# A change to a kernel

A Trainium2 kernel in Tile. Each change is traced through the code before it is run; then its result is given, and at the end why.

## The inputs

From the reference program:

~~~python
D_MODEL = 2048
BATCH = 1
SEQ = 256
DEPTH = 1
RET_H = 4
RET_DK = 256
RET_DV = 256
RET_W = RET_H * RET_DK
HG_H = 8
HG_DK = 128
HG_DV = 128
HG_W = HG_H * HG_DK
CHUNK = 128
IN_SIZES = [RET_W] * 4 + [HG_W] * 4 + [D_MODEL] * 2
IN_COLS = sum(IN_SIZES)
D_FF = 5632
CONV_W = 3
ROPE_BASE = 10000.0
NORM_EPS = 1e-6
HEAD_EPS = 1e-5
kernel_name = "hybrid_retention_hgrn2_convffn_adaln"
_drawn_inputs = setup_inputs
def setup_inputs(seed: int = 0) -> dict:
    key = jax.random.key(seed)
    ks = jax.random.split(key, 20)
    f32 = jnp.float32
    L = DEPTH
    nrm = lambda k, shape, scale: jax.random.normal(k, shape, f32) * scale
    x = nrm(ks[0], (BATCH, SEQ, D_MODEL), 1.0)
    c = nrm(ks[1], (BATCH, D_MODEL), 1.0)
    offset = jax.random.randint(ks[2], (BATCH, 1), 0, 1024, dtype=jnp.int32)
    positions = offset + jnp.arange(SEQ, dtype=jnp.int32)[None, :]
    return {
        "x": x,
        "c": c,
        "positions": positions,
        "w_ada": nrm(ks[3], (L, D_MODEL, 6 * D_MODEL), D_MODEL ** -0.5),
        "b_ada": nrm(ks[4], (L, 6 * D_MODEL), 0.01),
        "g_norm1": 1.0 + nrm(ks[5], (L, D_MODEL), 0.01),
        "w_in": nrm(ks[6], (L, D_MODEL, IN_COLS), D_MODEL ** -0.5),
        "w_ret_o": nrm(ks[7], (L, RET_H * RET_DV, D_MODEL), (RET_H * RET_DV) ** -0.5),
        "w_hg_o": nrm(ks[8], (L, HG_H * HG_DV, D_MODEL), (HG_H * HG_DV) ** -0.5),
        "w_out": nrm(ks[9], (L, D_MODEL, D_MODEL), D_MODEL ** -0.5),
        "hg_lb": nrm(ks[10], (L + 1, HG_W), 1.0),
        "g_norm2": 1.0 + nrm(ks[11], (L, D_MODEL), 0.01),
        "w_up": nrm(ks[12], (L, D_MODEL, 2 * D_FF), D_MODEL ** -0.5),
        "conv_w": nrm(ks[13], (L, CONV_W, 2 * D_FF), CONV_W ** -0.5),
        "conv_b": nrm(ks[14], (L, 2 * D_FF), 0.01),
        "w_down": nrm(ks[15], (L, D_FF, D_MODEL), D_FF ** -0.5),
        "g_final": 1.0 + nrm(ks[16], (D_MODEL,), 0.01),
    }
def setup_inputs(seed=0):
    import zlib
    import numpy as np
    out = dict(_drawn_inputs(seed))
    spreads = {}
    factors = {'b_ada': 3.334,
     'g_norm1': 8.0,
     'hg_lb': 3.11,
     'g_norm2': 8.0,
     'conv_b': 8.0,
     'g_final': 5.79}
    for name, (base, spread) in spreads.items():
        noise = np.random.default_rng([zlib.crc32(name.encode()), seed]).standard_normal(out[name].shape)
        drawn = base * np.exp(spread * noise) if base else spread * noise
        out[name] = __import__('jax').numpy.asarray(drawn.astype(out[name].dtype))
    for name, factor in factors.items():
        out[name] = (out[name] * factor).astype(out[name].dtype)
    return out
~~~

## The kernel

This version passes the check below. Parts that the changes do not touch are left out, as marked.

~~~python
import math
from collections import deque
from contextlib import ExitStack
import numpy as np
import concourse.bass as bass
import concourse.tile as tile
from concourse import mybir
from concourse._compat import with_exitstack
from concourse.masks import make_identity
F32 = mybir.dt.float32
F32R = mybir.dt.float32r
I32 = mybir.dt.int32
AF = mybir.ActivationFunctionType
ALU = mybir.AluOpType
P = 128
D = 2048
T = 256
NT = T // P
KT = D // P
RH, RD = 4, 256
HH, HD = 8, 128
W1 = 1024
FF = 5632
FT = FF // P
# ... lines 25 to 31 stand in the diff
ROWS = (C_HI, C_HI + G, C_RV, C_RV + G)
GW = 2 * G
LEVELS = (64, 32, 16, 8, 4, 2, 1)
TWO_PI = 2.0 * math.pi
def _two_pi_parts():
    a = np.float32(6.28125)
    b = np.float32(round((TWO_PI - float(a)) * 2**18) / 2**18)
    c = np.float32(TWO_PI - float(a) - float(b))
    return float(a), float(b), float(c)
class Kernel:
    def __init__(self, ctx, tc, a):
        self.tc, self.nc, self.a = tc, tc.nc, a
        self.consts = ctx.enter_context(tc.tile_pool(name="consts", bufs=1))
        self.wp = ctx.enter_context(tc.tile_pool(name="wp", bufs=1))
        self.sb = ctx.enter_context(tc.tile_pool(name="sb", bufs=1))
        self.ps = ctx.enter_context(tc.tile_pool(name="ps", bufs=1, space=bass.MemoryType.PSUM))
        self.back = [deque(), deque()]
        self.rate = [0.0, 0.0]
        self.credit = [0.0, 0.0]
        self.n = 0
    def blk(self, shape, dtype=F32, name="b"):
        self.n += 1
        return self.sb.tile(shape, dtype, name=f"{name}_{self.n}", tag="k4", bufs=27)
    def s2(self, shape, dtype=F32, name="m"):
        self.n += 1
# ... lines 57 to 72 stand in the diff
    def pace(self, q, us, steps):
        self.rate[q] = us / steps
        self.credit[q] = 0.0
    def turn(self, q):
        try:
            return next(self.back[q][0])
        except StopIteration:
            self.back[q].popleft()
            return 0.0
    def pump(self, part=1.0):
        for q in (1, 0):
            if not self.back[q]:
                self.credit[q] = 0.0
# ... lines 86 to 92 stand in the diff
                self.turn(q)
    def load(self, src, m, w):
        self.n += 1
        raw = self.wp.tile([P, m, w], F32, name=f"raw_{self.n}", tag="raw", bufs=8)
        self.nc.sync.dma_start(out=raw, in_=src)
        return raw
    def split(self, raw, i, m):
        nc = self.nc
        w = raw.shape[2]
        self.n += 1
        wh = self.wp.tile([P, m, w], F32R, name=f"wh_{self.n}", tag="wh", bufs=4)
        wl = self.wp.tile([P, m, w], F32R, name=f"wl_{self.n}", tag="wl", bufs=4)
        nc.scalar.activation(wh, raw[:, i : i + m, :], AF.Copy)
        nc.vector.tensor_tensor(wl, raw[:, i : i + m, :], wh.bitcast(F32), ALU.subtract)
        return wh, wl
    def pieces(self, src, kts):
        for k in range(0, kts, 2):
            m = min(2, kts - k)
            raw = self.load(src[:, k : k + m, :], m, G)
            wh, wl = self.split(raw, 0, m)
            yield [(k + j, wh[:, j, :], wl[:, j, :]) for j in range(m)]
    def mm_rows(self, ps, act, wh, wl, first, last):
        nc = self.nc
# ... lines 116 to 148 stand in the diff
        make_identity(nc, self.ident)
        self.ones = c.tile([P, P], F32, name="ones")
        nc.vector.memset(self.ones, 1.0)
        self.eps1 = c.tile([P, 1], F32, name="eps1")
        nc.vector.memset(self.eps1, NORM_EPS)
        self.eps2 = c.tile([P, 1], F32, name="eps2")
        nc.vector.memset(self.eps2, HEAD_EPS)
        self.halfpi = c.tile([P, 1], F32, name="halfpi")
        nc.vector.memset(self.halfpi, math.pi / 2)
        self.sc = c.tile([P, D], F32, name="sc")
        for u in range(2):
            row = self.blk([1, GW], name="crow")
            nc.scalar.dma_start(out=row, in_=a["c"][:, u * GW : (u + 1) * GW])
            nc.scalar.activation(row, row, AF.Silu)
            nc.gpsimd.partition_broadcast(self.sc[:, u * GW : (u + 1) * GW], row)
    def small_loads(self):
        nc, a, c = self.nc, self.a, self.consts
        def ld(name, shape, dt=F32):
            t = c.tile(shape, dt, name=name)
            nc.gpsimd.dma_start(out=t, in_=a[name])
            return t
        self.badaT = ld("badaT", [P, 6, KT])
        self.gn1 = ld("gn1", [P, KT])
        self.gn2 = ld("gn2", [P, KT])
        self.gf = ld("gf", [P, KT])
# ... lines 174 to 177 left out
        self.convw = ld("convw", [P, 4, 2 * FT])
    def rstd(self, ss, n, eps, cols, name="rs"):
        nc = self.nc
        r = self.small([P, cols], name=name)
        nc.scalar.activation(r, ss, AF.Sqrt, bias=eps, scale=1.0 / n)
        nc.vector.reciprocal(r, r)
        return r
    def load_x(self):
        out = [self.blk([P, 4, T], name="xT") for _ in range(4)]
        for i in range(4):
            self.nc.sync.dma_start(out=out[i], in_=self.a["xT"][:, 4 * i : 4 * i + 4, :])
        return out
# ... lines 190 to 207 stand in the diff
        nc.vector.tensor_tensor(sq[0][:, :2, :], sq[0][:, :2, :], sq[0][:, 2:, :], ALU.add)
# ... lines 209 to 239 stand in the diff
    def trig(self):
        nc, c = self.nc, self.consts
        self.cos = c.tile([P, T], F32, name="cos")
        self.sin = c.tile([P, T], F32, name="sin")
        pos = self.s1([P, T], I32, name="pos")
        nc.gpsimd.dma_start(out=pos, in_=self.a["pos"].to_broadcast([P, T]))
        ang = self.s1([P, T], name="ang")
        n = self.s1([P, T], name="n")
        nc.vector.tensor_copy(ang, pos)
        nc.vector.tensor_scalar(ang, ang, self.freq, None, ALU.mult)
        magic = 12582912.0
        nc.vector.tensor_scalar(n, ang, 1.0 / TWO_PI, magic, ALU.mult, ALU.add)
        nc.vector.tensor_scalar(n, n, magic, None, ALU.subtract)
        yield 1.0
        for part in _two_pi_parts():
            nc.vector.scalar_tensor_tensor(ang, n, -part, ang, ALU.mult, ALU.add)
# ... lines 256 to 258 left out
        nc.scalar.activation(self.cos, n, AF.Sin, bias=self.halfpi, scale=-1.0)
        yield 1.3
    def lower_bound(self):
        nc, c = self.nc, self.consts
        self.lb = c.tile([P, HH], F32, name="lb")
        self.lb1 = c.tile([P, HH], F32, name="lb1")
        m = self.small([P, HH], name="lbm", bufs=1)
        e = self.small([P, 2, HH], name="lbe", bufs=1)
        nc.vector.tensor_tensor(m, self.lbT[:, 0, :], self.lbT[:, 1, :], ALU.max)
        for i in range(2):
            nc.vector.tensor_tensor(e[:, i, :], self.lbT[:, i, :], m, ALU.subtract)
        nc.scalar.activation(e, e, AF.Exp)
        nc.vector.tensor_tensor(m, e[:, 0, :], e[:, 1, :], ALU.add)
        nc.vector.reciprocal(m, m)
        nc.vector.tensor_tensor(self.lb, e[:, 0, :], m, ALU.mult)
        nc.vector.tensor_scalar(self.lb1, self.lb, -1.0, 1.0, ALU.mult, ALU.add)
        yield 1.0
    def to_T(self, src, b):
        ps = self.po()
        for j in range(2):
# ... lines 279 to 320 stand in the diff
        for h in range(4):
            nc.tensor.matmul(ps[:, h * P : (h + 1) * P], lhsT=ke[:, h, :], rhs=qe[:, h, :], start=True, stop=True)
        a01 = self.s2([P, 4, P], name="a01")
        nc.scalar.activation(a01, ps.rearrange("p (h t) -> p h t", h=4), AF.Copy)
        for c in range(2):
            ps = self.po()
            for h in range(4):
                nc.tensor.matmul(ps[:, h * P : (h + 1) * P], lhsT=k[:, h, c * P : (c + 1) * P], rhs=q[:, h, c * P : (c + 1) * P], start=True, stop=True)
            nc.vector.copy_predicated(at[:, :, c * P : (c + 1) * P], self.dmask[:, None, :].to_broadcast([P, 4, P]), ps.rearrange("p (h t) -> p h t", h=4))
            yield 0.7
        kt = self.blk([P, 4, T], name="kt")
        nc.gpsimd.memset(kt, 0.0)
        for lev, n in enumerate(LEVELS):
            def halves(z):
                return z.rearrange("p h (b n) -> p (h b) n", n=2 * n)
            bb, qq, kk, kd = halves(b), halves(q), halves(k), halves(kt)
            e = halves(self.blk([P, 4, T], name="e"))
# ... lines 338 to 346 stand in the diff
                nc.vector.tensor_tensor(kd[:, :, :n], e[:, :, :n], kk[:, :, :n], ALU.mult)
            yield 1.2
            ps = self.po()
            for h in range(4):
# ... lines 351 to 361 stand in the diff
            for h in range(4):
                cols = slice(h * P, (h + 1) * P)
                nc.tensor.matmul(ps[:, cols], lhsT=at[:, h, t * P : (t + 1) * P], rhs=v[:, t, cols], start=True, stop=t == 0)
                if t == 1:
                    nc.tensor.matmul(ps[:, cols], lhsT=a01[:, h, :], rhs=v[:, 0, cols], start=False, stop=True)
            ss = self.small([P, 4], name="ssh")
            sq = self.s2([P, P], name="sqh")
# ... lines 369 to 376 stand in the diff
        tmp = self.blk([P, 4, T], name="rtmp")
        cos, sin = (z[:, None, :].to_broadcast([P, 4, T]) for z in (self.cos, self.sin))
        nc.vector.tensor_tensor(tmp, src, sin, ALU.mult)
        yield 1.1
        nc.vector.tensor_tensor(src, src, cos, ALU.mult)
        yield 1.1
        s, t = (z.rearrange("p (h u) t -> p h u t", u=2) for z in (src, tmp))
# ... lines 384 to 390 stand in the diff
        qT, kT = rq, rk
        st = self.blk([P, 2, 3 * P], name="st")
        decay = self.blk([P, 2, 3 * P], name="decay")
        nc.gpsimd.dma_start(out=decay, in_=self.a["decay"][:, 2 * hb : 2 * hb + 2, :])
        for h in range(2):
            ps = self.po()
            for u in range(2):
                nc.tensor.matmul(ps[:, :T], lhsT=kT[:, 2 * h + u, :P], rhs=qT[:, 2 * h + u, :], start=u == 0, stop=u == 1)
            for u in range(2):
                nc.tensor.matmul(ps[:, T : 3 * P], lhsT=kT[:, 2 * h + u, P:], rhs=qT[:, 2 * h + u, P:], start=u == 0, stop=u == 1)
            nc.vector.tensor_tensor(st[:, h, :], ps[:, : 3 * P], decay[:, h, :], ALU.mult)
            yield 0.5
        o = self.blk([P, NT, G], name="or")
        for t in range(NT):
            ps = self.po()
            st6 = self.small([P, 2, 6], name="st6")
            mv = self.small([P, 2, 2], name="mv")
            for h in range(2):
                cols = slice(h * RD, (h + 1) * RD)
                if t == 0:
                    nc.tensor.matmul(ps[:, cols], lhsT=st[:, h, :P], rhs=v[:, 0, cols], start=True, stop=True)
                else:
                    nc.tensor.matmul(ps[:, cols], lhsT=st[:, h, P:T], rhs=v[:, 0, cols], start=True, stop=False)
                    nc.tensor.matmul(ps[:, cols], lhsT=st[:, h, T:], rhs=v[:, 1, cols], start=False, stop=True)
            for h in range(2):
                nc.vector.bn_stats(st6[:, h, :], ps[:, h * RD : (h + 1) * RD])
                nc.vector.bn_aggr(mv[:, h, :], st6[:, h, :])
            r = self.rstd(mv[:, :, 1], 1, self.eps2, 2, name="rsr")
            nb = self.small([P, 2], name="nb")
            nc.vector.scalar_tensor_tensor(nb, mv[:, :, 0], -1.0, r, ALU.mult, ALU.mult)
            for h in range(2):
                cols = slice(h * RD, (h + 1) * RD)
                nc.scalar.activation(o[:, t, cols], ps[:, cols], AF.Identity, bias=nb[:, h : h + 1], scale=r[:, h : h + 1])
# ... lines 424 to 438 stand in the diff
    def run(self):
        nc, a = self.nc, self.a
        c = self.consts
        self.gate = {}
        self.constants()
        self.norm_x()
        self.small_loads()
        s1 = c.tile([P, KT], F32, name="s1")
        t1 = c.tile([P, KT], F32, name="t1")
        self.sc2 = c.tile([P, KT], F32, name="sc2")
# ... lines 449 to 560 stand in the diff
        for i in range(FT // 2):
            if i % 2 == 0:
                gT.append(self.blk([P, 4, T], name="gT"))
            self.up_group(i, h2T, gT)
        h2T = None
        self.down(gT, x1, g2)
    def squares(self, x, sqs, add):
        for u in range(2):
            sq = self.s2([P, 2, T], name="sq")
            self.nc.scalar.activation(sq, x[:, 2 * u : 2 * u + 2, :], AF.Square)
            if add and sqs:
                self.nc.vector.tensor_tensor(sqs[0], sqs[0], sq, ALU.add)
            else:
                sqs.append(sq)
# ... lines 575 to 585 stand in the diff
            for kt, wh, wl in step:
                act = h2T[kt // 2][:, kt % 2, :]
                for j in range(4):
                    cs = slice(j * P, (j + 1) * P)
                    nc.tensor.matmul(ps[j], lhsT=wh[:, cs], rhs=act, start=kt == 0, stop=False)
                    nc.tensor.matmul(ps[j][:, :T], lhsT=wl[:, cs], rhs=act[:, :T], start=False, stop=kt == KT - 1)
            self.pump(len(step) / 2)
        us = []
        for j in range(4):
            ct = 2 * i + j if j < 2 else FT + 2 * i + j - 2
            y = self.s1([P, T], name="uy")
            u = self.s1([P, T], name="u")
            nc.scalar.activation(y, ps[j][:, T:], AF.Copy)
            nc.vector.tensor_tensor(y, y, ps[j][:, :T], ALU.add)
            w = [self.convw[:, n, ct : ct + 1] for n in range(4)]
            nc.scalar.activation(u, y, AF.Identity, bias=w[3], scale=w[2])
            nc.vector.scalar_tensor_tensor(u[:, 1:], y[:, : T - 1], w[1], u[:, 1:], ALU.mult, ALU.add)
            nc.vector.scalar_tensor_tensor(u[:, 2:], y[:, : T - 2], w[0], u[:, 2:], ALU.mult, ALU.add)
            if j < 2:
                nc.scalar.activation(u, u, AF.Silu)
            us.append(u)
        for j in range(2):
            kt = 2 * i + j
            nc.vector.tensor_tensor(gT[kt // 4][:, kt % 4, :], us[j], us[2 + j], ALU.mult)
    def down(self, gT, x1, g2):
# ... lines 611 to 635 stand in the diff
            if k % 4 == 3:
                nc.sync.dma_start(out=a["out"][:, k - 3 : k + 1, :], in_=x1[k // 4])
@with_exitstack
def layer_kernel(ctx: ExitStack, tc: tile.TileContext, aps):
    Kernel(ctx, tc, aps).run()
def _pack(w):
    k, n = w.shape
    return np.ascontiguousarray(w.reshape(k // P, P, n).transpose(1, 0, 2))
def _groups(w, starts):
    return np.stack([_pack(w[:, s : s + G]) for s in starts])
def _tables():
    t = np.arange(P)
    lmask = np.zeros((P, len(LEVELS), 64), np.int32)
    for i, n in enumerate(LEVELS):
        cols = t.reshape(-1, 2, n)[:, 1, :].reshape(-1)
        lmask[:, i, :] = (t[:, None] // (2 * n) == cols[None, :] // (2 * n)) & (t[:, None] % (2 * n) < n)
    dmask = np.eye(P, dtype=np.int32)
    gamma = np.float32(1.0) - np.exp2(np.float32(-5.0) - np.arange(RH, dtype=np.float32))
# ... lines 654 to 659 left out
    return {
        "lmask": lmask,
        "dmask": dmask,
        "decay": np.ascontiguousarray(decay, dtype=np.float32),
        "freq": np.ascontiguousarray(freq.astype(np.float32).reshape(P, 1)),
    }
def _arrays(x, c, positions, w_ada, b_ada, g_norm1, w_in, w_ret_o, w_hg_o, w_out, hg_lb, g_norm2, w_up, conv_w, conv_b, w_down, g_final):
    cols = lambda v: np.ascontiguousarray(v.reshape(-1, P).T)
    wada, win, wup = w_ada[0], w_in[0], w_up[0]
    out = {
        "xT": _pack(np.ascontiguousarray(x[0].T)),
        "c": c.reshape(1, D),
        "pos": positions.reshape(1, T),
        "badaT": np.ascontiguousarray(b_ada[0].reshape(6, KT, P).transpose(2, 0, 1)),
        "gn1": cols(g_norm1[0]),
        "gn2": cols(g_norm2[0]),
        "lbT": np.ascontiguousarray(hg_lb.reshape(2, HH, P).transpose(2, 0, 1)),
        "convw": np.ascontiguousarray(np.concatenate([conv_w[0], conv_b], axis=0).reshape(4, 2 * FT, P).transpose(2, 0, 1)),
        "gf": cols(g_final),
        "wb": _groups(win, [C_HG, C_HG + G, C_RG, C_RG + G]),
        "wab": _groups(win, [z + j * G for z in (C_GB, C_GA) for j in range(4)]),
        "whg": _groups(w_hg_o[0], [j * G for j in range(4)]),
        "wret": _groups(w_ret_o[0], [j * G for j in range(4)]),
        "wout": _groups(w_out[0], [j * G for j in range(4)]),
# ... lines 684 to 694 stand in the diff
    out["gate1"] = adaT[2]
    out["gate2"] = adaT[5]
    out.update(_tables())
    return out
def build(shapes):
    import concourse.bacc as bacc
    nc = bacc.Bacc("TRN2", target_bir_lowering=False, num_devices=1)
    aps = {}
    for name, (shape, dtype) in shapes.items():
        aps[name] = nc.dram_tensor(f"in_{name}", shape, mybir.dt.from_np(np.dtype(dtype)), kind="ExternalInput").ap()
    aps["out"] = nc.dram_tensor("out_0", (P, KT, T), F32, kind="ExternalOutput").ap()
# ... lines 706 to 708 left out
def kernel(**inputs):
    from concourse.bass_utils import run_bass_kernel_spmd
    arrays = _arrays(**{k: np.asarray(v) for k, v in inputs.items()})
    nc = build({k: (v.shape, v.dtype) for k, v in arrays.items()})
    r = run_bass_kernel_spmd(nc, [{f"in_{k}": v for k, v in arrays.items()}], core_ids=[0])
    return np.ascontiguousarray(np.asarray(r.results[0]["out_0"]).transpose(2, 1, 0)).reshape(1, T, D)
~~~

## The check

Each version is built for the chip and then run in the instruction-level simulator with its race detector on. The run must end, and the outputs must be finite and agree with the reference within bounds. A version can fail by a data race, a semaphore race, a deadlock, NaN or inf, wrong values, a read of memory that it has not written, or a refusal by the build. The simulator fills memory that was never written with NaN and refuses most reads of bytes that still belong to an earlier tile. Tile gives a tile its slot at its first write; tiles of one tag take their slots in the order in which the code first writes them, while other ready work may be reordered; a deadlock over slots is found when the kernel is built.

## Change 1, to the kernel above

~~~diff
--- before.py
+++ after.py
@@ -25,7 +25,10 @@
 G = 512
 NORM_EPS = 1e-6
 HEAD_EPS = 1e-5
-CHUNKS = (2, 2, 3, 4, 5)
+FIRST = 4
+RESIDENT = 2
+ADA_EVERY = 10.5
+LAG = 2
 C_RQ, C_RK, C_RV, C_RG, C_HQ, C_HF, C_HI, C_HG = (i * W1 for i in range(8))
 C_GA, C_GB = 8 * W1, 8 * W1 + D
 ATT = (C_HF, C_HF + G, C_HQ, C_HQ + G, C_HI, C_HI + G, C_RQ, C_RQ + G, C_RK, C_RK + G, C_RV, C_RV + G)
@@ -57,16 +60,25 @@
         return self.sb.tile(shape, dtype, name=f"{name}_{self.n}", tag="k2", bufs=5)
     def s1(self, shape, dtype=F32, name="h"):
         self.n += 1
-        return self.sb.tile(shape, dtype, name=f"{name}_{self.n}", tag="k1", bufs=8)
+        return self.sb.tile(shape, dtype, name=f"{name}_{self.n}", tag="k1", bufs=7)
     def small(self, shape, dtype=F32, name="s", bufs=4):
         self.n += 1
         return self.sb.tile(shape, dtype, name=f"{name}_{self.n}", tag=name, bufs=bufs)
     def pg(self):
         self.n += 1
-        return self.ps.tile([P, 2, G], F32, name=f"pg_{self.n}", tag="pg", bufs=2)
+        t = self.ps.tile([P, 2, G], F32, name=f"pg_{self.n}", tag="pg", bufs=2)
+        return [t[:, 0, :], t[:, 1, :], t]
     def po(self):
         self.n += 1
         return self.ps.tile([P, G], F32, name=f"po_{self.n}", tag="po", bufs=4)
+    def po2(self):
+        return [self.po(), self.po(), None]
+    def parts(self, ps, rows):
+        w = 1 if rows else 2
+        if ps[2] is not None:
+            z = ps[2]
+            return [(slice(0, 2 * w), z if rows else z.rearrange("p u (j t) -> p (u j) t", j=2))]
+        return [(slice(u * w, (u + 1) * w), ps[u].rearrange("p (j t) -> p j t", j=w)) for u in range(2)]
     def start(self, gen, q=0):
         self.back[q].append(gen)
         return gen
@@ -86,7 +98,11 @@
                 continue
             self.credit[q] += self.rate[q] * part
             while self.back[q] and self.credit[q] > 0:
-                self.credit[q] -= self.turn(q)
+                us = self.turn(q)
+                if us is None:
+                    self.credit[q] = 0.0
+                else:
+                    self.credit[q] -= us
     def finish(self, *gens):
         for q in (1, 0):
             while any(g is b for b in self.back[q] for g in gens):
@@ -116,33 +132,39 @@
         for t in range(NT):
             hi = act[:, t * P : (t + 1) * P]
             lo = act[:, T + t * P : T + (t + 1) * P]
-            nc.tensor.matmul(ps[:, t, :], lhsT=hi, rhs=wh, start=first, stop=False)
-            nc.tensor.matmul(ps[:, t, :], lhsT=hi, rhs=wl, start=False, stop=False)
-            nc.tensor.matmul(ps[:, t, :], lhsT=lo, rhs=wh, start=False, stop=last)
+            nc.tensor.matmul(ps[t], lhsT=hi, rhs=wh, start=first, stop=False)
+            nc.tensor.matmul(ps[t], lhsT=hi, rhs=wl, start=False, stop=False)
+            nc.tensor.matmul(ps[t], lhsT=lo, rhs=wh, start=False, stop=last)
     def mm_cols(self, ps, act, wh, wl, first, last, tiles=range(4)):
         nc = self.nc
         hi, lo = act[:, :T], act[:, T:]
         for j in tiles:
             cs = slice(j * P, (j + 1) * P)
-            out = ps[:, j // 2, j % 2 * T : (j % 2 + 1) * T]
+            out = ps[j // 2][:, j % 2 * T : (j % 2 + 1) * T]
             nc.tensor.matmul(out, lhsT=wh[:, cs], rhs=hi, start=first and j % 2 == 0, stop=False, skip_group_check=True)
             nc.tensor.matmul(out, lhsT=wh[:, cs], rhs=lo, start=False, stop=False, skip_group_check=True)
             nc.tensor.matmul(out, lhsT=wl[:, cs], rhs=hi, start=False, stop=last, skip_group_check=True)
-    def group(self, mm, src, hT, kt0, kts):
-        ps = self.pg()
-        for step in self.pieces(src, kts):
+    def products(self, mm, ps, src, act, k0, kts, hold=0, first=True, last=True):
+        held = []
+        for step in self.pieces(src[:, k0 : k0 + kts, :], kts):
             for kt, wh, wl in step:
-                mm(ps, hT[(kt0 + kt) // 2][:, (kt0 + kt) % 2, :], wh, wl, kt == 0, kt == kts - 1)
+                if kt >= kts - hold:
+                    held.append((kt, wh, wl))
+                else:
+                    mm(ps, act(k0 + kt), wh, wl, first and kt == 0, last and kt == kts - 1)
             self.pump(len(step) / 2)
+        for j in range(4 if held else 0):
+            for kt, wh, wl in held:
+                self.mm_cols(ps, act(k0 + kt), wh, wl, kt == 0, kt == kts - 1, [j])
         return ps
-    def rows(self, *args):
-        return self.group(self.mm_rows, *args)
-    def cols(self, *args):
-        return self.group(self.mm_cols, *args).rearrange("p u (j t) -> p (u j) t", j=2)
+    def rows(self, src, act, k0=0, kts=KT, ps=None):
+        return self.parts(self.products(self.mm_rows, ps or self.pg(), src, act, k0, kts), True)
+    def cols(self, src, act, k0=0, kts=KT, ps=None, hold=0):
+        return self.parts(self.products(self.mm_cols, ps or self.pg(), src, act, k0, kts, hold), False)
     def put_split(self, dst, src):
         nc = self.nc
-        nc.scalar.activation(dst[:, :T], src, AF.Copy)
-        nc.vector.tensor_tensor(dst[:, T:], src, dst[:, :T].bitcast(F32), ALU.subtract)
+        nc.scalar.activation(dst[:, :, :T], src, AF.Copy)
+        nc.vector.tensor_tensor(dst[:, :, T:], src, dst[:, :, :T].bitcast(F32), ALU.subtract)
     def constants(self):
         nc, a, c = self.nc, self.a, self.consts
         self.ident = c.tile([P, P], F32, name="ident")
@@ -190,18 +212,16 @@
     def total(self, ps, parts):
         for i, z in enumerate(parts):
             self.nc.tensor.matmul(ps, lhsT=self.ones, rhs=z, start=i == 0, stop=i == len(parts) - 1)
-    def token_rstd(self, ps):
-        r = self.s1(list(ps.shape), name="tr")
+    def token_rstd(self, ps, r):
         self.nc.scalar.activation(r, ps, AF.Sqrt, bias=self.eps1, scale=1.0 / D)
         self.nc.vector.reciprocal(r, r)
-        return r
     def norm_x(self):
         nc = self.nc
-        self.xrT = self.load_x()
+        self.xT = self.load_x()
         sq = []
         for i in range(4):
             z = self.blk([P, 4, T], name="sq")
-            nc.scalar.activation(z, self.xrT[i], AF.Square)
+            nc.scalar.activation(z, self.xT[i], AF.Square)
             sq.append(z)
         for i in range(1, 4):
             nc.vector.tensor_tensor(sq[0], sq[0], sq[i], ALU.add)
@@ -209,31 +229,37 @@
         nc.vector.tensor_tensor(sq[0][:, 0, :], sq[0][:, 0, :], sq[0][:, 1, :], ALU.add)
         ps = self.po()[:, :T]
         self.total(ps, [sq[0][:, 0, :]])
-        r = self.token_rstd(ps)
-        for i in range(4):
-            nc.vector.tensor_tensor(self.xrT[i], self.xrT[i], r[:, None, :].to_broadcast([P, 4, T]), ALU.mult)
-    def ada_dot(self, src, dst):
+        self.rx = self.consts.tile([P, T], F32, name="rx")
+        self.token_rstd(ps, self.rx)
+    def modulated(self, dst, x, k, sc, sh, r):
+        nc = self.nc
+        kk = slice(k, k + 1)
+        h = self.s1([P, T], name="h")
+        nc.vector.scalar_tensor_tensor(h, x[k // 4][:, k % 4, :], sc[:, kk], r, ALU.mult, ALU.mult)
+        nc.scalar.activation(dst[:, :T], h, AF.Identity, bias=sh[:, kk])
+        nc.vector.scalar_tensor_tensor(dst[:, T:], h, sh[:, kk], dst[:, :T].bitcast(F32), ALU.add, ALU.subtract)
+    def ada_dot(self, src, bias, dst):
         nc = self.nc
         part = self.small([P, 2], name="dot")
         for u in range(2):
             raw = self.load(src[:, u * GW : (u + 1) * GW], 1, GW)
             nc.vector.scalar_tensor_tensor(raw[:, 0, :], raw[:, 0, :], 1.0, self.sc[:, u * GW : (u + 1) * GW], ALU.mult, ALU.mult, accum_out=part[:, u : u + 1])
-        nc.vector.tensor_tensor(dst, part[:, 0:1], part[:, 1:2], ALU.add)
+        nc.vector.scalar_tensor_tensor(dst, part[:, 0:1], bias, part[:, 1:2], ALU.add, ALU.add)
     def scale_shift(self, name, k, sc, sh, blk_sc, blk_sh, gn):
         nc = self.nc
         kk = slice(k, k + 1)
         for u, (z, b) in enumerate(((sc, blk_sc), (sh, blk_sh))):
-            self.ada_dot(self.a[name][k, u], z[:, kk])
-            nc.vector.tensor_tensor(z[:, kk], z[:, kk], self.badaT[:, b, kk], ALU.add)
-            yield 2.4
-        nc.vector.scalar_tensor_tensor(sc[:, kk], sc[:, kk], 1.0, gn[:, kk], ALU.add, ALU.mult)
+            self.ada_dot(self.a[name][k, u], self.badaT[:, b, kk], z[:, kk])
+            if u == 0:
+                nc.vector.scalar_tensor_tensor(sc[:, kk], sc[:, kk], 1.0, gn[:, kk], ALU.add, ALU.mult)
+            yield 2.35
     def gate_cols(self, name, block):
         gate = self.consts.tile([P, KT], F32, name=name)
         self.gate[name] = gate
         for k in range(KT):
-            self.ada_dot(self.a[name][k], gate[:, k : k + 1])
+            kk = slice(k, k + 1)
+            self.ada_dot(self.a[name][k], self.badaT[:, block, kk], gate[:, kk])
             yield 2.35
-        self.nc.vector.tensor_tensor(gate, gate, self.badaT[:, block, :], ALU.add)
     def ada2(self):
         for k in range(KT):
             yield from self.scale_shift("ada2", k, self.sc2, self.sh2, 4, 3, self.gn2)
@@ -279,42 +305,36 @@
             for t in range(NT):
                 self.nc.tensor.transpose(ps[:, (2 * j + t) * P : (2 * j + t + 1) * P], src[:, t, (b + j) * P : (b + j + 1) * P], self.ident)
         return ps.rearrange("p (j t) -> p j t", j=2)
-    def hgrn(self, hb, hf, hq, v):
+    def hgrn(self, hb, hf, hq, v, gates):
         nc = self.nc
         f = self.blk([P, 4, T], name="f")
+        k = self.blk([P, 4, T], name="k")
+        b = self.blk([P, 4, T], name="b")
         nc.scalar.activation(f, hf, AF.Sigmoid)
         for h in range(4):
-            g = 4 * hb + h
-            nc.vector.tensor_scalar(f[:, h, :], f[:, h, :], self.lb1[:, g : g + 1], self.lb[:, g : g + 1], ALU.mult, ALU.add)
-        yield 0.8
-        l0 = self.blk([P, 4, T], name="l0")
-        l1 = self.blk([P, 4, T], name="l1")
-        nc.vector.tensor_scalar(l0, f, 2.0**-62, None, ALU.max)
-        nc.vector.tensor_scalar(l1, f, 2.0**62, 1.0, ALU.mult, ALU.min)
-        nc.vector.tensor_scalar(l1, l1, 2.0**-64, None, ALU.max)
-        yield 1.8
-        nc.scalar.activation(l0, l0, AF.Ln)
-        nc.scalar.activation(l1, l1, AF.Ln)
-        k = f
-        nc.vector.tensor_scalar(k, f, -1.0, 1.0, ALU.mult, ALU.add)
-        nc.vector.tensor_tensor(l0, l0, l1, ALU.add)
-        yield 1.7
-        b = l1
+            g = slice(4 * hb + h, 4 * hb + h + 1)
+            nc.scalar.activation(f[:, h, :], f[:, h, :], AF.Identity, bias=self.lb[:, g], scale=self.lb1[:, g])
+        nc.scalar.activation(k, f, AF.Identity, bias=self.ones[:, 0:1], scale=-1.0)
+        nc.vector.tensor_scalar(f, f, 2.0**-116, None, ALU.max)
+        nc.scalar.activation(f, f, AF.Sqrt)
+        nc.scalar.activation(f, f, AF.Ln)
+        yield 0.6
         for h in range(4):
             for c in range(2):
                 x = slice(c * P, (c + 1) * P)
-                nc.vector.tensor_tensor_scan(b[:, h, x], self.ones, l0[:, h, x], 0.0, ALU.mult, ALU.add)
+                nc.vector.tensor_tensor_scan(b[:, h, x], self.ones, f[:, h, x], 0.0, ALU.mult, ALU.add)
             yield 0.7
+        f = None
         q = self.blk([P, 4, T], name="q")
         nc.scalar.activation(q, hq, AF.Silu)
         at = self.blk([P, 4, T], name="at")
         nc.gpsimd.memset(at, 0.0)
         ke = self.s2([P, 4, P], name="ke")
         qe = self.s2([P, 4, P], name="qe")
-        nc.scalar.activation(qe, b[:, :, P:], AF.Exp)
+        nc.scalar.activation(qe, b[:, :, P:], AF.Exp, scale=2.0)
         nc.vector.tensor_tensor(qe, qe, q[:, :, P:], ALU.mult)
         nc.vector.tensor_tensor(ke, b[:, :, P - 1 : P].to_broadcast([P, 4, P]), b[:, :, :P], ALU.subtract)
-        nc.scalar.activation(ke, ke, AF.Exp)
+        nc.scalar.activation(ke, ke, AF.Exp, scale=2.0)
         nc.vector.tensor_tensor(ke, ke, k[:, :, :P], ALU.mult)
         yield 1.8
         ps = self.po()
@@ -338,9 +358,9 @@
             nc.vector.tensor_tensor(e, bb, bb[:, :, n - 1 : n].to_broadcast([P, 2 * T // n, 2 * n]), ALU.subtract)
             eq = self.s2([P, 2 * T], name="eq")
             eqv = eq.rearrange("p (b n) -> p b n", n=n)
-            nc.scalar.activation(eqv, e[:, :, n:], AF.Exp)
+            nc.scalar.activation(eqv, e[:, :, n:], AF.Exp, scale=2.0)
             if n > 1:
-                nc.scalar.activation(e[:, :, :n], e[:, :, :n], AF.Exp, scale=-1.0)
+                nc.scalar.activation(e[:, :, :n], e[:, :, :n], AF.Exp, scale=-2.0)
             yield 1.1
             nc.vector.tensor_tensor(eqv, eqv, qq[:, :, n:], ALU.mult)
             if n > 1:
@@ -351,11 +371,19 @@
                 for c in range(2):
                     j = 2 * h + c
                     nc.tensor.matmul(ps[:, j * 64 : (j + 1) * 64], lhsT=(kt if n > 1 else k)[:, h, c * P : (c + 1) * P], rhs=eq[:, j * 64 : (j + 1) * 64], start=True, stop=True)
+            if n >= 32:
+                for z in range(0, P, 2 * n):
+                    dst = at[z : z + n].rearrange("p h (c t) -> p (h c) t", c=2)[:, :, z + n : z + 2 * n]
+                    nc.scalar.activation(dst, ps[z : z + n].rearrange("p (j t) -> p j t", j=8)[:, :, z // 2 : z // 2 + n], AF.Copy)
+                yield 0.1
+                continue
             nb = 64 // n
             dst = at.rearrange("p h (c b u n) -> p (h c) b u n", c=2, u=2, n=n)[:, :, :, 1, :]
             msk = self.lmask[:, lev, :].rearrange("p (b n) -> p b n", n=n)[:, None, :, :].to_broadcast([P, 8, nb, n])
             nc.vector.copy_predicated(dst, msk, ps.rearrange("p (h b n) -> p h b n", h=8, n=n))
             yield 0.7
+        while len(gates) <= hb:
+            yield None
         o = self.blk([P, NT, G], name="oh")
         for t in range(NT):
             ps = self.po()
@@ -369,8 +397,10 @@
             for h in range(4):
                 nc.scalar.activation(sq, ps[:, h * P : (h + 1) * P], AF.Square, accum_out=ss[:, h : h + 1])
             r = self.rstd(ss, HD, self.eps2, 4, name="rsh")
-            nc.vector.tensor_tensor(o[:, t, :].rearrange("p (h d) -> p h d", h=4), ps.rearrange("p (h d) -> p h d", h=4), r[:, :, None].to_broadcast([P, 4, P]), ALU.mult)
-            yield 0.8
+            for h in range(4):
+                cols = slice(h * P, (h + 1) * P)
+                nc.vector.scalar_tensor_tensor(o[:, t, cols], ps[:, cols], r[:, h : h + 1], gates[hb][:, t, cols], ALU.mult, ALU.mult)
+            yield 1.1
         self.oh[hb] = o
     def rope(self, src):
         nc = self.nc
@@ -384,7 +414,7 @@
         nc.vector.tensor_tensor(s[:, :, 0, :], s[:, :, 0, :], t[:, :, 1, :], ALU.subtract)
         nc.vector.tensor_tensor(s[:, :, 1, :], s[:, :, 1, :], t[:, :, 0, :], ALU.add)
         yield 1.2
-    def retention(self, hb, rq, rk, v):
+    def retention(self, hb, rq, rk, v, gates):
         nc = self.nc
         yield from self.rope(rq)
         yield from self.rope(rk)
@@ -424,15 +454,13 @@
             yield 1.2
         self.orr[hb] = o
     def gated(self, o, gate):
-        nc = self.nc
-        nc.vector.tensor_tensor(o, o, gate, ALU.mult)
-        yield 1.1
+        if gate is not None:
+            self.nc.vector.tensor_tensor(o, o, gate, ALU.mult)
+            yield 1.1
         out = []
         for b in range(0, 4, 2):
             og = self.blk([P, 2, 2 * T], F32R, name="og")
-            ps = self.to_T(o, b)
-            for j in range(2):
-                self.put_split(og[:, j, :], ps[:, j, :])
+            self.put_split(og, self.to_T(o, b))
             out.append(og)
             yield 0.8
         return out
@@ -449,112 +477,128 @@
         self.sh2 = c.tile([P, KT], F32, name="sh2")
         self.oh, self.orr = [None, None], [None, None]
         hT = [None] * 8
-        def make_h(k0, m):
-            for k in range(k0, k0 + m):
-                if hT[k // 2] is None:
-                    hT[k // 2] = self.blk([P, 2, 2 * T], F32R, name="hT")
-                h = self.s1([P, T], name="h")
-                nc.scalar.activation(h, self.xrT[k // 4][:, k % 4, :], AF.Identity, bias=t1[:, k : k + 1], scale=s1[:, k : k + 1])
-                self.put_split(hT[k // 2][:, k % 2, :], h)
-        def ada1(ks):
-            for k in ks:
-                yield from self.scale_shift("ada1", k, s1, t1, 1, 0, self.gn1)
-                make_h(k, 1)
-                yield 0.4
-        for _ in ada1(range(CHUNKS[0])):
-            pass
+        def act(k):
+            return hT[k // 2][:, k % 2, :]
+        def ada1(k):
+            yield from self.scale_shift("ada1", k, s1, t1, 1, 0, self.gn1)
+            if k % 2 == 0:
+                hT[k // 2] = self.blk([P, 2, 2 * T], F32R, name="hT")
+            self.modulated(act(k), self.xT, k, s1, t1, self.rx)
+            yield 0.7
+        accs = [self.blk([P, NT, G] if c0 in ROWS else [P, 4, T], name="p") for c0 in ATT]
+        done = [0] * len(ATT)
+        mms = [self.mm_rows if c0 in ROWS else self.mm_cols for c0 in ATT]
+        def take(g, ps, fresh):
+            for at, z in self.parts(ps, ATT[g] in ROWS):
+                dst = accs[g][:, at, :]
+                if fresh:
+                    nc.scalar.activation(dst, z, AF.Copy)
+                else:
+                    nc.vector.tensor_tensor(dst, dst, z, ALU.add)
+        ada = [ada1(k) for k in range(KT)]
+        ps = [self.po2(), self.po2(), self.pg(), self.pg()][:FIRST]
+        for k in range(2):
+            for _ in ada[k]:
+                pass
+            for g in range(FIRST):
+                (step,) = self.pieces(a["wa"][g][:, k : k + 1, :], 1)
+                mms[g](ps[g], act(k), step[0][1], step[0][2], k == 0, k == 1 and g >= RESIDENT)
+        for gen in ada[2:]:
+            self.start(gen, 1)
         self.start(self.trig())
         self.start(self.lower_bound())
-        k0 = 0
-        accs, att = [], []
-        last = len(CHUNKS) - 1
-        for ci, m in enumerate(CHUNKS):
-            steps = (m + 1) // 2
-            if ci < last:
-                nxt = self.start(ada1(range(k0 + m, k0 + m + CHUNKS[ci + 1])), 1)
-                self.pace(1, 5.3 * CHUNKS[ci + 1], len(ATT) * steps - 2)
-                self.pace(0, 3.5, 2 * len(ATT) * steps)
+        for g in range(FIRST):
+            done[g] = 2
+            if g >= RESIDENT:
+                take(g, ps[g], True)
+        self.pace(1, 5.6, ADA_EVERY / 2)
+        self.pace(0, 3.5, 24)
+        work = 2 * FIRST
+        g = FIRST
+        att, gates = [], []
+        while min(done) < KT:
+            have = min(KT, 2 + int((work - LAG) / ADA_EVERY))
+            m = have - done[g]
+            if m > 0:
+                self.finish(*ada[:have])
+                if g < RESIDENT:
+                    self.products(mms[g], ps[g], a["wa"][g], act, done[g], m, first=False, last=have == KT)
+                    if have == KT:
+                        take(g, ps[g], True)
+                else:
+                    take(g, self.products(mms[g], self.pg(), a["wa"][g], act, done[g], m), done[g] == 0)
+                done[g] = have
+                work += m
+                for hb in range(2):
+                    for kind, first in ((self.hgrn, 0), (self.retention, 6)):
+                        gs = [first + hb, first + 2 + hb, first + 4 + hb]
+                        if g in gs and min(done[i] for i in gs) == KT:
+                            self.pace(0, 14.0, 24)
+                            att.append(self.start(kind(hb, *(accs[i] for i in gs), gates)))
             else:
-                self.pace(0, 14.0, 6 * steps)
-            for gi, col0 in enumerate(ATT):
-                rows = col0 in ROWS
-                ps = (self.rows if rows else self.cols)(a[f"wa{ci}"][gi], hT, k0, m)
-                if ci == 0:
-                    accs.append(self.blk([P, NT, G] if rows else [P, 4, T], name="p"))
-                    nc.scalar.activation(accs[gi], ps, AF.Copy)
-                else:
-                    nc.vector.tensor_tensor(accs[gi], accs[gi], ps, ALU.add)
-                if ci == last and gi in (4, 5):
-                    hb = gi - 4
-                    att.append(self.start(self.hgrn(hb, accs[hb], accs[2 + hb], accs[4 + hb])))
-                if ci == last and gi in (10, 11):
-                    hb = gi - 10
-                    att.append(self.start(self.retention(hb, accs[6 + hb], accs[8 + hb], accs[10 + hb])))
-            if ci < last:
-                self.finish(nxt)
-            k0 += m
-        self.xrT = None
+                work += 0.5
+            g = (g + 1) % len(ATT)
+            if have == KT and done[0] < KT:
+                g = min(i for i in range(len(ATT)) if done[i] < KT)
+        self.xT = None
         del accs
         g1 = self.start(self.gate_cols("gate1", 2), 1)
         ada2 = self.start(self.ada2(), 1)
         self.pace(0, 92.0 + 11.0, 84)
-        self.pace(1, 46.0, 96)
-        gates, sgb, sga = [], [], []
+        self.pace(1, 68.0, 96)
+        sgb, sga = [], []
         for j in range(4):
-            ps = self.rows(a["wb"][j], hT, 0, KT)
-            gates.append(self.blk([P, NT, G], name="gt"))
-            nc.scalar.activation(gates[j], ps, AF.Silu)
+            ps = self.rows(a["wb"][j], act)
+            gt = self.blk([P, NT, G], name="gt")
+            for at, z in ps:
+                nc.scalar.activation(gt[:, at, :], z, AF.Silu)
+            gates.append(gt)
         og = [[], []]
         def gating(i):
             for hb in range(2):
-                og[i] += yield from self.gated((self.oh, self.orr)[i][hb], gates[2 * i + hb])
+                og[i] += yield from self.gated((self.oh, self.orr)[i][hb], gates[2 + hb] if i else None)
         att.append(self.start(gating(0)))
         att.append(self.start(gating(1)))
         for j in range(8):
-            ps = self.cols(a["wab"][j], hT, 0, KT)
             gt = self.blk([P, 4, T], name="gt")
-            nc.scalar.activation(gt, ps, AF.Sigmoid)
+            for at, z in self.cols(a["wab"][j], act):
+                nc.scalar.activation(gt[:, at, :], z, AF.Sigmoid)
             (sgb if j < 4 else sga).append(gt)
         hT = None
         self.finish(*att)
-        self.pace(1, 66.0, 60)
+        self.pace(1, 44.0, 60)
         for j in range(4):
-            ps = self.cols(a["whg"][j], og[0], 0, 8)
-            nc.vector.tensor_tensor(sgb[j], sgb[j], ps, ALU.mult)
+            for at, z in self.cols(a["whg"][j], lambda k: og[0][k // 2][:, k % 2, :], 0, 8):
+                nc.vector.tensor_tensor(sgb[j][:, at, :], sgb[j][:, at, :], z, ALU.mult)
         og[0] = None
         mT = []
         for j in range(4):
-            ps = self.cols(a["wret"][j], og[1], 0, 8)
-            nc.vector.tensor_tensor(sga[j], sga[j], ps, ALU.mult)
+            for at, z in self.cols(a["wret"][j], lambda k: og[1][k // 2][:, k % 2, :], 0, 8):
+                nc.vector.tensor_tensor(sga[j][:, at, :], sga[j][:, at, :], z, ALU.mult)
             nc.vector.tensor_tensor(sga[j], sga[j], sgb[j], ALU.add)
             for u in range(2):
                 m = self.blk([P, 2, 2 * T], F32R, name="mT")
-                for i in range(2):
-                    self.put_split(m[:, i, :], sga[j][:, 2 * u + i, :])
+                self.put_split(m, sga[j][:, 2 * u : 2 * u + 2, :])
                 mT.append(m)
         og = sga = sgb = None
         self.finish(g1)
         x1 = self.load_x()
         sqs = []
         for j in range(4):
-            ps = self.cols(a["wout"][j], mT, 0, KT)
+            ps = self.cols(a["wout"][j], lambda k: mT[k // 2][:, k % 2, :], hold=8 * (j == 3))
             self.residual(x1[j], ps, "gate1", j)
             self.squares(x1[j], sqs, j < 3)
         mT = None
         self.finish(ada2)
         ps = self.po()[:, :T]
         self.total(ps, [z[:, i, :] for z in sqs for i in range(2)])
-        r = self.token_rstd(ps)
+        r = self.s1([P, T], name="tr")
+        self.token_rstd(ps, r)
         h2T = []
         for k in range(KT):
             if k % 2 == 0:
                 h2T.append(self.blk([P, 2, 2 * T], F32R, name="h2T"))
-            dst = h2T[k // 2][:, k % 2, :]
-            kk = slice(k, k + 1)
-            h = self.s1([P, T], name="h")
-            nc.vector.scalar_tensor_tensor(h, x1[k // 4][:, k % 4, :], self.sc2[:, kk], r, ALU.mult, ALU.mult)
-            nc.scalar.activation(dst[:, :T], h, AF.Identity, bias=self.sh2[:, kk])
-            nc.vector.scalar_tensor_tensor(dst[:, T:], h, self.sh2[:, kk], dst[:, :T].bitcast(F32), ALU.add, ALU.subtract)
+            self.modulated(h2T[k // 2][:, k % 2, :], x1, k, self.sc2, self.sh2, r)
         g2 = self.start(self.gate_cols("gate2", 5), 1)
         self.pace(1, 38.0, 160)
         gT = []
@@ -575,11 +619,13 @@
     def residual(self, x, ps, gate, j):
         for i in range(4):
             g = self.gate[gate][:, 4 * j + i : 4 * j + i + 1]
-            self.nc.vector.scalar_tensor_tensor(x[:, i, :], ps[:, i, :], g, x[:, i, :], ALU.mult, ALU.add)
+            for at, z in ps:
+                if at.start <= i < at.stop:
+                    self.nc.vector.scalar_tensor_tensor(x[:, i, :], z[:, i - at.start, :], g, x[:, i, :], ALU.mult, ALU.add)
     def up_group(self, i, h2T, gT):
         nc = self.nc
         if i % 2:
-            ps = [z[:, u, :] for z in (self.pg(), self.pg()) for u in range(2)]
+            ps = self.pg()[:2] + self.pg()[:2]
         else:
             ps = [self.po() for _ in range(4)]
         for step in self.pieces(self.a["wup"][i], KT):
@@ -611,25 +657,23 @@
         nc, a = self.nc, self.a
         gs = []
         sqs = []
+        def act(kt):
+            if kt == 2 * len(gs):
+                z = self.blk([P, 2, 2 * T], F32R, name="gs")
+                self.put_split(z, gT[kt // 4][:, kt % 4 : kt % 4 + 2, :])
+                gs.append(z)
+            return gs[kt // 2][:, kt % 2, :]
+        self.finish(g2)
         for j in range(4):
-            ps = self.pg()
-            for step in self.pieces(a["wdown"][j], FT):
-                for kt, wh, wl in step:
-                    if j == 0:
-                        if kt % 2 == 0:
-                            gs.append(self.blk([P, 2, 2 * T], F32R, name="gs"))
-                        self.put_split(gs[kt // 2][:, kt % 2, :], gT[kt // 4][:, kt % 4, :])
-                    self.mm_cols(ps, gs[kt // 2][:, kt % 2, :], wh, wl, kt == 0, kt == FT - 1)
-                self.pump(len(step) / 2)
-            ps = ps.rearrange("p u (j t) -> p (u j) t", j=2)
+            ps = self.cols(a["wdown"][j], act, 0, FT, self.pg() if j % 2 else self.po2(), hold=8 * (j == 3))
             if j == 0:
                 gT = None
-                self.finish(g2)
             self.residual(x1[j], ps, "gate2", j)
             self.squares(x1[j], sqs, j < 3)
         ps = self.po()[:, :T]
         self.total(ps, [z[:, i, :] for z in sqs for i in range(2)])
-        r = self.token_rstd(ps)
+        r = self.s1([P, T], name="tr")
+        self.token_rstd(ps, r)
         for k in range(KT):
             z = x1[k // 4][:, k % 4, :]
             nc.vector.scalar_tensor_tensor(z, z, self.gf[:, k : k + 1], r, ALU.mult, ALU.mult)
@@ -684,11 +728,7 @@
         "wdown": _groups(w_down[0], [j * G for j in range(4)]),
         "wup": np.stack([_pack(np.concatenate([wup[:, 2 * i * P : 2 * (i + 1) * P], wup[:, FF + 2 * i * P : FF + 2 * (i + 1) * P]], axis=1)) for i in range(FT // 2)]),
     }
-    k0 = 0
-    for ci, m in enumerate(CHUNKS):
-        rows = slice(k0 * P, (k0 + m) * P)
-        out[f"wa{ci}"] = _groups(win[rows], ATT)
-        k0 += m
+    out["wa"] = _groups(win, ATT)
     adaT = np.ascontiguousarray(wada.T).reshape(6, KT, P, D)
     out["ada1"] = np.ascontiguousarray(adaT[[1, 0]].transpose(1, 0, 2, 3))
     out["ada2"] = np.ascontiguousarray(adaT[[4, 3]].transpose(1, 0, 2, 3))
~~~

### Trace

**Step 1. Hunks in order.**
- Constants: CHUNKS goes; FIRST=4, RESIDENT=2, ADA_EVERY=10.5, LAG=2.
- Tag `k1` goes from 8 to 7 slots. `pg()` returns two bank views plus the tile, `po2()` two `po` banks plus None, `parts()` the output views.
- `pump` handles a yield of None.
- `mm_rows`/`mm_cols` index a list. `products` adds `hold`. `put_split` takes 3-D.
- `token_rstd` writes a given tile. `xT` stays raw and `rx` lives in consts. `modulated` is new. `ada_dot` adds the bias.
- `hgrn`: half-log through Sqrt, Exp scale ±2, direct copies for n>=32, wait for `gates`, gate fused into the output.
- `gated`: optional gate.
- `run`: work-driven loop over `wa`, twelve `accs`, two of them resident in PSUM.
- `residual`, `up_group`, `down`: list views, lazy `gs`, `finish(g2)` first.
- `_arrays`: one `wa`.

**Step 2. PSUM budget.** `pg` holds 2×2 banks and `po` 4, so 8. Groups 0 and 1 take `po2()` each, which is all four `po` slots until their `take`. Does anything ask for `po` in between? `norm_x` asks earlier, and its bank is free after `token_rstd`. `trig`, `lower_bound` and `ada1` write no PSUM. Groups 2 and 3 use `pg` and are taken straight after `k == 1`. The first later `po` user is `hgrn`, so its start point matters.

**Step 3. The work loop by hand.** work=8, g=4.
- g4: have=2, m=2, work 10. g5: 12. g6: 14. g7: int(12/10.5)=1, have 3, work 17.
- g10: work 23, have 4, then 27. g0: work 31, have 4, m=2.
- Mid: g4 at work 86, have 10, m=5, work 91.
- Late: g0 at 123 has 13; g1 gives 14; g2 14; g3 15; g4 15; g5 at work 150: int(148/10.5)=14, have 16, m=6.

Then `have == KT and done[0] < KT` sets g=0. g0 does m=3 and g1 m=2, both with `last` true, and both are taken. g2 does 2. g3 does 1 and starts hgrn(1), since groups 1, 3, 5 are done. g4 starts hgrn(0). g5 has m=0 and adds 0.5. g6 to g11 do 6,5,5,4,4,3, starting retention(0) and retention(1). All four generators start once. The first `po` request follows both resident takes, so there is no cycle on `po`.

**Step 4. Accumulation flags.** For a column group `start=first and j % 2 == 0` clears a bank once; j=1 and j=3 find clear bits and overwrite. The Trainium skill's PSUM page gives this idiom for disjoint columns in one bank. Resident calls pass `first=False`, so nothing clears again, and each resident bank has no other writer. In `products` with hold=8, held kt is 8..15 or 36..43, so `kt == 0` is false there.

**Step 5. Held weights.** Eight kts are four pieces, hence four `wh` and four `wl` tiles against bufs=4. The held range starts at an even piece both for 16 and for 44. Pumped work uses only `raw`. A fifth `wh` is first written in a later group, after the tail matmuls have been issued. It fits exactly.

**Step 6. Can None spin for ever?** hgrn(1) waits until `len(gates)` is 2. `pump` sets credit to 0, and its inner while ends. `finish(*ada...)` and `finish(g1)` turn queue 1 only, where nothing yields None. `finish(*att)` follows four appends. The list passed to the generators is the one appended to; the later line rebinds only `sgb, sga`. It ends.

**Step 7. Tag k4, 27 slots.** Main loop: xT 4, hT 8, accs 12, so 24. All ada generators are finished at g5, so xT is dead when hgrn begins. In hgrn(1)'s levels: hT 8, accs 10, k,b,q,at,kt,e 6, so 24, and 25 with the first gate tile. Credit to that point is about 14 pumps × 0.58 = 8.2; each later group adds 8 × 1.23 = 9.8. The printed yields put the end of hgrn(1)'s levels near 26.4, about the end of wb[1].

hgrn(0)'s levels: hT 8, accs 7, oh 1, gates 3, six temporaries: 25 after wb[3], 26 if the first sigmoid tile arrives, 27 even if a second does. Some yields may stand in unprinted lines, but one more group of delay still fits. Retention: after wab[1], 8 + 6 + oh 2 + gates 2 + 2 + st/decay 2 = 22. The ~78 µs remaining fits in the 118 paced before hT goes.

`down`: x1 4, gs 22 and the last gT 1, so 27 at the final `gs`. Exactly enough.

**Step 8. Tag k1 at 7.** `up_group` keeps four u plus a transient y, so 5. `tr` plus rotating `h` is small, and trig holds 3. Space: `rx` adds 1 KiB per partition and the dropped slot returns 1 KiB.

**Step 9. hgrn arithmetic.** k = 1 − f is taken before `ALU.max`. f ≥ 2^-116 gives sqrt ≥ 2^-58, inside the 2^±62-like range that the old code kept for Ln. b is half the cumulative log; every Exp that reads b or its differences has scale 2.0 or -2.0, and both halves have arguments ≤ 0. The sqrt table's error, at the 58 ULP that the page measured, costs about 1e-5 per token in the log, small. Overflow is not reachable.

**Step 10. Direct copies.** n=64: z=0, rows 0..63, columns 64..127, source offset 0. n=32: z=0 and 64, rows z..z+31, destination z+32..z+63, source z//2 = 0 or 32. `eq` packs second halves as block·n, so 64 maps to 32. This equals the `lmask` region. Both sides are [n, 8, n]; partition starts are 0 and 64, same on both.

**Step 11. Scale and bias.** `scalar_tensor_tensor(dst, part0, bias, part1, add, add)` is the dot plus bias. sc then takes (sc+1)·gn at u=0. `modulated` forms x·sc·r + sh, the same value as the old pre-scaled xrT path. `badaT` and `gn1` are loaded by `small_loads` before the first ada; `rx` is written in `norm_x`.

**Step 12. Views and names.** `parts` gives [P,1,512] or [P,2,256] for split banks, matching `at` slices. `residual` covers i=0..3 once each. In `down`, `act` makes `gs` when kt == 2·len(gs): 22 tiles in j=0, none later because kt<44. `gT = None` comes after that. `hT = None` and `del accs` follow the last calls. Products with odd k0, such as 13, use `act(k0 + kt)` with a matching slice of `wa`. hgrn(0) and (1) take gates[0] and [1], the C_HG groups; retention takes gates[2+hb].

**Step 13. Weighing.** No fault survives. The riskiest accesses are the resident `po` banks, closed by `take` for g0 and g1 running before g3 starts hgrn(1), and the k4 pool, tight at 27 in `down` and possibly in hgrn(0). The forecast is a pass, with slot pressure the main doubt.

Verdict before the run: it passes the check (chance of passing: 88 in 100).

### Result

The version passed the check.

## Why change 1 passed

A near version read memory that it had not written, or went out of bounds:

~~~text
RuntimeError: Attempt to read data for sbuf tensor p_13_138 (id: 37) accessed memory that's potentially conflicting with
  - crow_2_85 (line 57, id: 13)
~~~

From that version to this one:

~~~diff
--- before.py
+++ after.py
@@ -99,5 +99,9 @@
             self.credit[q] += self.rate[q] * part
             while self.back[q] and self.credit[q] > 0:
-                self.credit[q] -= self.turn(q)
+                us = self.turn(q)
+                if us is None:
+                    self.credit[q] = 0.0
+                else:
+                    self.credit[q] -= us
     def finish(self, *gens):
         for q in (1, 0):
@@ -379,4 +383,6 @@
             nc.vector.copy_predicated(dst, msk, ps.rearrange("p (h b n) -> p h b n", h=8, n=n))
             yield 0.7
+        while len(gates) <= hb:
+            yield None
         o = self.blk([P, NT, G], name="oh")
         for t in range(NT):
@@ -409,5 +415,5 @@
         nc.vector.tensor_tensor(s[:, :, 1, :], s[:, :, 1, :], t[:, :, 0, :], ALU.add)
         yield 1.2
-    def retention(self, hb, rq, rk, v):
+    def retention(self, hb, rq, rk, v, gates):
         nc = self.nc
         yield from self.rope(rq)
@@ -524,11 +530,10 @@
                 done[g] = have
                 work += m
-                if have == KT:
-                    hb = g % 2
-                    if g in (4, 5):
-                        att.append(self.start(self.hgrn(hb, accs[hb], accs[2 + hb], accs[4 + hb], gates)))
-                        self.pace(0, 14.0, 24)
-                    if g in (10, 11):
-                        att.append(self.start(self.retention(hb, accs[6 + hb], accs[8 + hb], accs[10 + hb])))
+                for hb in range(2):
+                    for kind, first in ((self.hgrn, 0), (self.retention, 6)):
+                        gs = [first + hb, first + 2 + hb, first + 4 + hb]
+                        if g in gs and min(done[i] for i in gs) == KT:
+                            self.pace(0, 14.0, 24)
+                            att.append(self.start(kind(hb, *(accs[i] for i in gs), gates)))
             else:
                 work += 0.5
@@ -544,7 +549,9 @@
         sgb, sga = [], []
         for j in range(4):
-            gates.append(self.blk([P, NT, G], name="gt"))
-            for at, z in self.rows(a["wb"][j], act):
-                nc.scalar.activation(gates[j][:, at, :], z, AF.Silu)
+            ps = self.rows(a["wb"][j], act)
+            gt = self.blk([P, NT, G], name="gt")
+            for at, z in ps:
+                nc.scalar.activation(gt[:, at, :], z, AF.Silu)
+            gates.append(gt)
         og = [[], []]
         def gating(i):
~~~

The easiest place to break is the start of `hgrn(1)`. Groups 0 and 1 are `RESIDENT`: their sums stay in `po` banks, and `accs[0]` and `accs[1]` get their first write only in `take(g, ps[g], True)` at `have == KT`. Recounting the loop, `have` first reaches 16 at g=5 (work 150), when `done[1]` is 14 and `done[3]` is 15.

The near version tested only `have == KT` and `g in (4, 5)`, so it started `hgrn` on `accs[1]`, `accs[3]`, `accs[5]` at that point. Pumps during group 0 then traced its first read of `hf` before any write of `accs[1]`. The name fits: two `crow`, four `xT`, four `sq` and one `po` use numbers 1 to 11, so `p_13` is `accs[1]`. The message shows its bytes conflicting with `crow_2`.

`min(done[i] for i in gs) == KT` keeps the start back. It first holds for 1, 3, 5 at g=3, after both resident takes. The rule is from code and message: a generator may trace a read of a tile only once the write of the bytes that it reads has been traced. Tile's ordering cannot supply a write that comes later in the code. `while len(gates) <= hb` guards the gate tiles likewise.

On a chip. No chip run of this version is shown, and a pass in the simulator leaves that open.

The trace in hindsight. The forecast was right. Step 3 decided it: its recount (g5 jumping to 16 with `done[1]` at 14, then `hgrn(1)` starting at g3 and `hgrn(0)` at g4) checks out, and step 13 names `take` before that start as the closing line. Step 6 closed the gate wait. The pass settles the doubt of step 7 over `k4` for build and simulator: 27 slots sufficed. Its position of `hgrn(1)` was an estimate. Accuracy of the Sqrt and Ln route on silicon, step 9, is not run.

To carry over. When loop work is reordered so that groups finish out of index order, run the counter to the first group that completes. Check that each consumer's start condition covers all its inputs, including those whose first SBUF write is deferred because they stay in PSUM.
